# A change to a kernel

A Trainium2 kernel in Tile. Each change is traced through the code before it is run; then its result is given, and at the end why.

## The inputs

From the reference program:

~~~python
D_MODEL = 1024
BATCH = 1
SEQ = 256
DEPTH = 2
N_MIXERS = 2
SB_HEADS = 16
SB_HEAD_DIM = D_MODEL // SB_HEADS
Q_BLOCK = 128
D_RNN = (D_MODEL * 5) // 4
LRU_BLOCKS = 10
LRU_BLOCK_W = D_RNN // LRU_BLOCKS
CONV_W = 4
LRU_C = 8.0
D_FF = ((8 * D_MODEL // 3 + 127) // 128) * 128
N_SUB = 3
MACARON_W = 0.5
EPS = 1e-6
N_SB_LAYERS = (DEPTH + 1) // 2
N_LRU_LAYERS = DEPTH // 2
kernel_name = "hybrid_stickbreak_rglru_macaron_adaln"
_drawn_inputs = setup_inputs
def setup_inputs(seed: int = 0) -> dict:
    key = jax.random.key(seed)
    ks = jax.random.split(key, 24)
    D = D_MODEL
    f32 = jnp.float32
    nrm = lambda k, shape, s: jax.random.normal(k, shape, f32) * s
    x = nrm(ks[0], (BATCH, SEQ, D), 1.0)
    c = nrm(ks[1], (BATCH, D), 1.0)
    mod_w = nrm(ks[2], (DEPTH, D, N_SUB * 3 * D), 0.2 * D ** -0.5)
    mod_b = nrm(ks[3], (DEPTH, N_SUB * 3 * D), 0.05)
    norm_g = 1.0 + nrm(ks[4], (DEPTH, N_SUB, D), 0.02)
    ffn_w_gu = nrm(ks[5], (DEPTH, 2, D, 2 * D_FF), D ** -0.5)
    ffn_w_down = nrm(ks[6], (DEPTH, 2, D_FF, D), D_FF ** -0.5)
    sb_w_qkv = nrm(ks[7], (N_SB_LAYERS, D, 3 * D), D ** -0.5)
    sb_w_o = nrm(ks[8], (N_SB_LAYERS, D, D), D ** -0.5)
    lru_w_in = nrm(ks[9], (N_LRU_LAYERS, D, 2 * D_RNN), D ** -0.5)
    lru_conv_w = nrm(ks[10], (N_LRU_LAYERS, CONV_W, D_RNN), CONV_W ** -0.5)
    lru_conv_b = nrm(ks[11], (N_LRU_LAYERS, D_RNN), 0.02)
    lru_w_r = nrm(ks[12], (N_LRU_LAYERS, LRU_BLOCKS, LRU_BLOCK_W, LRU_BLOCK_W), LRU_BLOCK_W ** -0.5)
    lru_b_r = nrm(ks[13], (N_LRU_LAYERS, D_RNN), 0.1)
    lru_w_i = nrm(ks[14], (N_LRU_LAYERS, LRU_BLOCKS, LRU_BLOCK_W, LRU_BLOCK_W), LRU_BLOCK_W ** -0.5)
    lru_b_i = nrm(ks[15], (N_LRU_LAYERS, D_RNN), 0.1)
    a_c = jax.random.uniform(ks[16], (N_LRU_LAYERS, D_RNN), f32, 0.9, 0.999)
    a0 = a_c ** (1.0 / LRU_C)
    lru_lambda = jnp.log(a0) - jnp.log1p(-a0)
    lru_w_out = nrm(ks[17], (N_LRU_LAYERS, D_RNN, D), D_RNN ** -0.5)
    final_norm_g = 1.0 + nrm(ks[18], (D,), 0.02)
    return {"x": x, "c": c, "mod_w": mod_w, "mod_b": mod_b, "norm_g": norm_g,
            "ffn_w_gu": ffn_w_gu, "ffn_w_down": ffn_w_down,
            "sb_w_qkv": sb_w_qkv, "sb_w_o": sb_w_o,
            "lru_w_in": lru_w_in, "lru_conv_w": lru_conv_w, "lru_conv_b": lru_conv_b,
            "lru_w_r": lru_w_r, "lru_b_r": lru_b_r, "lru_w_i": lru_w_i, "lru_b_i": lru_b_i,
            "lru_lambda": lru_lambda, "lru_w_out": lru_w_out, "final_norm_g": final_norm_g}
def setup_inputs(seed=0):
    import zlib
    import numpy as np
    out = dict(_drawn_inputs(seed))
    spreads = {}
    factors = {'lru_b_r': 8.0, 'lru_b_i': 3.405, 'final_norm_g': 2.909}
    for name, (base, spread) in spreads.items():
        noise = np.random.default_rng([zlib.crc32(name.encode()), seed]).standard_normal(out[name].shape)
        drawn = base * np.exp(spread * noise) if base else spread * noise
        out[name] = __import__('jax').numpy.asarray(drawn.astype(out[name].dtype))
    for name, factor in factors.items():
        out[name] = (out[name] * factor).astype(out[name].dtype)
    return out
~~~

## The kernel

This version passes the check below. Parts that the changes do not touch are left out, as marked.

~~~python
from contextlib import ExitStack
import concourse.bass as bass
import concourse.tile as tile
from concourse import mybir
from concourse._compat import with_exitstack
F32 = mybir.dt.float32
F32R = mybir.dt.float32r
BF16 = mybir.dt.bfloat16
AF = mybir.ActivationFunctionType
ALU = mybir.AluOpType
PSUM = bass.MemoryType.PSUM
P = 128
T = 256
TX = T + 2
D = 1024
KD = D // P
DFF = 2816
NF = DFF // P
DR = 1280
NR = DR // P
NB = NR // 2
S = 384
EPS = 1e-6
NEG = -1e30
LRU_C = 8.0
MAC = 0.5
CH = 2048
HALF = 1024
SQ = 8
NFIRST = 2
ZR = 76
LEAD = 5000.0
LAT0 = 950.0
WARM = 3
SMALL = (0, 7)
OFF_NG = 0
OFF_MB = OFF_NG + 6 * KD
OFF_FG = OFF_MB + 2 * 9 * KD
OFF_CW = OFF_FG + KD
OFF_CB = OFF_CW + 4 * NR
OFF_BR = OFF_CB + NR
OFF_BI = OFF_BR + NR
OFF_LAM = OFF_BI + NR
NPAR = OFF_LAM + NR
TABLES = {
    "silu": "silu_and_others",
    "sqrt": "sqrt_and_others",
    "lnexp": "natural_log_exp_and_others",
    "sig": "sigmoid_and_others",
    "exp": "exp_and_others",
    "gelu": "gelu_apprx_tanh_and_others",
}
TABLE_NS = 1283.0
CELL = P
LOOK, MARGIN = 6, 500.0
class Space:
    def __init__(self, name, cells, view, prev=()):
        self.name, self.cells, self.view, self.prev = name, cells, view, prev
        self.queue, self.head, self.live = [], 0, 0
        self.exclusive = False
        self.last = 0.0
        self.free = [0.0] * cells
    def fit(self, n):
        best = None
        for a in range(self.cells - n + 1):
            part = self.free[a : a + n]
            if None in part:
                continue
            t = max(part)
            if best is None or t < best[0]:
                best = (t, a)
        return best
    def drained(self):
        return self.head == len(self.queue) and self.live == 0
class Buf:
    def __init__(self, space=None, n=1, ap=None, name=""):
        self.space, self.n, self.fixed, self.name = space, n, ap, name
        self.at, self.uses, self.hist, self.all, self.users = None, 0, {}, [], []
    def __call__(self):
        return self.fixed if self.fixed is not None else self.space.view(self.at, self.n)
class Op:
    __slots__ = ("eng", "cost", "fn", "deps", "succ", "left", "ready", "allocs", "bufs", "table", "prio", "nominal",
                 "start", "end", "seq", "soft", "lat", "lead")
LAT = {"PE": 230.0, "ACT": 210.0, "DVE": 170.0, "DMA": 2000.0, "POOL": 200.0}
START = {"PE": 1170.0, "DVE": 2840.0, "ACT": 1960.0, "DMA": 1750.0}
SAME = {"PE": 0.0, "ACT": 140.0, "DVE": 60.0, "DMA": 0.0, "POOL": 100.0}
class Program:
    def __init__(self):
        self.ops, self.loads = [], {}
        self.pe = 0.0
    def op(self, eng, cost, fn, r=(), w=(), after=(), table=None, lat=None, lead=0.0):
        o = Op()
        o.eng, o.cost, o.fn, o.table, o.lat, o.lead = eng, cost, fn, table, lat, lead
        o.deps, o.succ, o.allocs, o.seq = {}, [], [], len(self.ops)
        o.nominal = self.pe if eng == "PE" else None
        if eng == "PE":
            self.pe += cost
            self.last_pe = o
        bufs = set()
        for acc, write in ((r, False), (w, True)):
            for b in acc:
                b, part = b if isinstance(b, tuple) else (b, None)
                bufs.add(b)
                if write and b.space is not None and not b.hist:
                    o.allocs.append(b)
                    b.space.queue.append(b)
                parts = list(b.hist) if part is None else [part, None]
                for q in parts:
                    h = b.hist.get(q)
                    if h is None:
                        continue
                    if h[0] is not None:
                        o.deps[h[0]] = True
                    if write:
                        for x in h[1]:
                            o.deps.setdefault(x, False)
                if write:
                    if part is None:
                        b.hist = {None: [o, []]}
                    else:
                        b.hist[part] = [o, []]
                else:
                    b.hist.setdefault(part, [None, []])[1].append(o)
        for x in after:
            o.deps.setdefault(x, False)
        o.deps.pop(o, None)
        for b in bufs:
            b.uses += 1
            b.users.append(o)
            if b.space is not None and b.space.exclusive:
                for x in b.all:
                    if x.eng != eng:
                        o.deps[x] = True
                b.all.append(o)
        o.bufs = bufs
        self.ops.append(o)
        return o
    @staticmethod
    def lag(a, b, data):
        if a.eng == b.eng:
            return SAME[a.eng] if data else 0.0
        return (a.lat or LAT[a.eng]) if data else 100.0
    def schedule(self):
        ops = self.ops
        for o in ops:
            for d, data in o.deps.items():
                d.succ.append((o, data))
        spaces = {b.space for o in ops for b in o.bufs if b.space is not None}
        for o in ops:
            o.soft = []
        for sp in spaces:
            alloc = {b: o for o in ops for b in o.allocs if b.space is sp}
            j, used = 0, 0
            for i, b in enumerate(sp.queue):
                if i:
                    alloc[sp.queue[i - 1]].soft.append((alloc[b], False))
                while j < len(sp.queue) and used + sp.queue[j].n <= sp.cells:
# ... lines 158 to 165 left out
        for o in reversed(ops):
# ... lines 167 to 169 left out
            for s, held in o.soft:
                p = min(p, s.prio - (o.cost + 100.0 if held else 0.0))
            o.prio = p - o.lead
        for o in ops:
            o.left, o.ready = len(o.deps), 0.0
        free = {e: START.get(e, 0.0) for e in LAT}
        cand = {e: [] for e in LAT}
        for o in ops:
# ... lines 178 to 316 left out
def c_act(n, psum=False, ptr=0):
    return (51.0 if psum else 93.0) + 0.8333 * n + 93.0 * ptr
def c_dve(n):
    return 68.0 + 1.042 * n
def c_mm(n, passes=3):
    return passes * (max(n, 256) / 2.4 + 2.5)
def c_dma(n):
    return n * P * 4 / 360.0 + 20.0
@with_exitstack
def trunk(ctx, tc, xT, cb, par, modw, gu0, gu, wdn, qk, wv, wo, win, wri, wout, out):
    nc = tc.nc
    act, dve, pe, pool, sp = nc.scalar, nc.vector, nc.tensor, nc.gpsimd, nc.sync
    ctx.enter_context(tc.manual_schedule())
    pr = Program()
    const = ctx.enter_context(tc.tile_pool(name="const", bufs=1))
    psum = ctx.enter_context(tc.tile_pool(name="ps", bufs=1, space=PSUM))
    def f32(ap):
        return ap.bitcast(F32)
    def ring(name, n, cols, dt=F32, pl=const):
        tiles = [pl.tile([P, cols], dt, tag=f"{name}{i}", name=f"{name}{i}") for i in range(n)]
        return Space(name, n, lambda at, _: tiles[at]), tiles
    banks, _ = ring("bank", 8, 512, pl=psum)
    banks.exclusive = True
    rawr, _ = ring("raw", 3, CH)
    modr, _ = ring("rawm", 3, D)
    whr, _ = ring("wh", 7, HALF, F32R)
# ... lines 343 to 360 left out
        def view(which):
            def v(at, n):
                enter(k)
                return phase["tiles"][which][:, at * CELL : (at + n) * CELL]
            return v
        ph["spaces"] = tuple(
            Space(f"ph{k}{n}", c, view(i), prev) for i, (n, c) in enumerate((("r", r_cells), ("f", f_cells), ("z", z_cells))))
        phases.append(ph)
        return ph["spaces"]
    def enter(k):
        if phase["now"] == k:
            return
        assert phase["now"] == k - 1
        if phase["stack"] is not None:
            phase["stack"].close()
        st = ExitStack()
        pl = st.enter_context(tc.tile_pool(name=f"ph{k}", bufs=1, reuse_waits="tile"))
        tiles = []
        for n, c, dt in zip("rfz", phases[k]["size"], (F32R, F32, F32R)):
            tiles.append(pl.tile([P, c * CELL], dt, name=f"arena{n}{k}") if c else None)
        phase.update(tiles=tiles, stack=st, now=k)
    def fixed(name, cols, dt=F32):
        return const.tile([P, cols], dt, tag=name, name=name)
    xall = fixed("x", KD * T)
    x = [Buf(ap=xall[:, d * T : (d + 1) * T]) for d in range(KD)]
    cact = Buf(ap=fixed("cact", D))
    pars = Buf(ap=fixed("pars", NPAR))
    eps_t = fixed("eps", 1)
    pool.memset(eps_t, EPS)
    ones = fixed("ones", P)
    pool.memset(ones, 1.0)
    t32 = at[0]
    pool.memset(t32, -1.0)
    pool.affine_select(t32[:, :P], t32[:, :P], [[-1, P]], ALU.is_ge, 0.0, base=0, channel_multiplier=1)
    ntri = fixed("ntri", P, F32R)
    dve.tensor_copy(ntri, t32[:, :P])
    none_ = fixed("none", P, F32R)
    dve.tensor_copy(none_, t32[:, P:])
    ident = fixed("ident", P, BF16)
    mask = fixed("mask", T, BF16)
    pool.affine_select(at[1][:, :P], ones, [[1, P]], ALU.is_equal, 0.0, base=0, channel_multiplier=-1)
    dve.tensor_copy(ident, at[1][:, :P])
    pool.memset(at[2], 0.0)
    for o in (0, P):
        pool.affine_select(at[2][:, o : o + P], at[2][:, o : o + P], [[1, P]], ALU.is_gt, NEG,
                           base=0, channel_multiplier=-1)
    dve.tensor_copy(mask, at[2])
    for t in xbt:
        pool.memset(t[:, 0:4], 0.0)
    lam = Buf(ap=fixed("lam", NR))
    nlam = Buf(ap=fixed("nlam", NR))
    nsp = Buf(ap=fixed("nsp", NR))
    psp = Buf(ap=fixed("psp", NR))
    def col(off, n=1):
        return pars()[:, off : off + n]
    def dma(dst, src, n, w, after=(), lat=None):
        return pr.op("DMA", c_dma(n), lambda: sp.dma_start(dst(), src), w=w, after=after, lat=lat)
    def A(o, i, f, n, r, w, table=None, psum=False, ptr=0, after=(), **kw):
        def fn():
            act.activation(o(), i(), f, **{k: (v() if callable(v) else v) for k, v in kw.items()})
        return pr.op("ACT", c_act(n, psum, ptr), fn, r, w, after, table)
    def V(fn, n, r, w, cost=None, ptr=0, lead=0.0):
        return pr.op("DVE", cost or c_dve(n) + 62.0 * ptr, fn, r, w, lead=lead)
    def load(src, n, name, chain=None, size=HALF):
        raw = Buf(rawr, name=f"raw_{name}")
        part = None
        if chain is None:
            dma(lambda: raw()[:, :n], src, n, [raw])
        res = []
        for a in range(0, n, size):
            m = min(n - a, size)
            if chain is not None:
                part = a
                chain(lambda a=a, m=m: raw()[:, a : a + m], src[:, a : a + m], m, [(raw, a)])
            h, lo = Buf(whr, name=f"wh_{name}"), Buf(wlr, name=f"wl_{name}")
            def fh(h=h, a=a, m=m):
                act.activation(h()[:, :m], raw()[:, a : a + m], AF.Copy)
            def fl(h=h, lo=lo, a=a, m=m):
                dve.tensor_tensor(lo()[:, :m], raw()[:, a : a + m], f32(h()[:, :m]), ALU.subtract)
            pr.op("ACT", c_act(m), fh, [(raw, part)], [h])
            V(fl, m, [(raw, part), h], [lo])
            res.append((h, lo))
        return res
    class Acc:
        def __init__(self, name):
            self.b = Buf(banks, name=name)
            self.started = False
        def group(self, part, o, w, wc, xs, xc, stop, parts=(None,), passes=(0, 1, 2)):
            b = self.b
            start = not self.started
            self.started = True
            wh, wl = w
            xh, xl = xs
            def fn():
                seq = ((wh, xh), (wh, xl), (wl, xh))
                for n, i in enumerate(passes):
                    u, v = seq[i]
                    pe.matmul(o(b()), wc(u()), xc(v()), start=start and n == 0, stop=stop and n == len(passes) - 1,
                              skip_group_check=True)
            n = xs_n[0]
            rd = [wh, wl] + [(t, q) for t in (xh, xl) for q in parts]
            if not start:
                rd.append((b, "start"))
            wr = [(b, part)] + ([(b, "start")] if start else [])
            return pr.op("PE", c_mm(n, len(passes)), fn, rd, wr)
    xs_n = [T]
    def group32(acc, part, o, w, wc, x32, xc, n, stop):
        b = acc.b
        start = not acc.started
        acc.started = True
        pr.op("PE", c_mm(n, 4), lambda: pe.matmul(o(b()), wc(w()), xc(x32()), start=start, stop=stop, skip_group_check=True),
              [w, x32] + ([] if start else [(b, "start")]), [(b, part)] + ([(b, "start")] if start else []))
    def group(acc, part, o, w, wc, xs, xc, n, stop, parts=(None,)):
        xs_n[0] = n
        return acc.group(part, o, w, wc, xs, xc, stop, parts)
    mraw, mfin = {}, {}
    def mod_tile(l, s, w, t, after=(), lat=None):
        key = (l, s, w)
        if key not in mraw:
            mraw[key] = Buf(ap=fixed(f"mr{l}{s}{w}", KD))
            mfin[key] = Buf(ap=fixed(f"mf{l}{s}{w}", KD))
        m = mraw[key]
        raw = Buf(modr)
        load_ = dma(raw, modw[l, (s * 3 + w) * KD + t], D, [raw], after, lat)
        def fn():
            dve.scalar_tensor_tensor(raw(), raw(), 1.0, cact(), ALU.mult, ALU.mult, accum_out=m()[:, t : t + 1])
        V(fn, D, [raw, cact], [raw, (m, t)], lead=0.0 if lat else LEAD)
        return load_
    def mod_final(l, s, w, t0=0, n=KD):
        m, f = mraw[l, s, w], mfin[l, s, w]
        b = OFF_MB + (l * 9 + s * 3 + w) * KD + t0
        rr = [(m, t) for t in range(t0, t0 + n)]
        ww = [(f, t) for t in range(t0, t0 + n)]
        mi = lambda: m()[:, t0 : t0 + n]
        fo = lambda: f()[:, t0 : t0 + n]
        if w == 0:
            V(lambda: dve.tensor_tensor(fo(), mi(), col(b, n), ALU.add), n, rr + [pars], ww)
            return
        V(lambda: dve.tensor_tensor(mi(), mi(), col(b, n), ALU.add), n, rr + [pars], rr)
        if w == 1:
            g = OFF_NG + (l * 3 + s) * KD + t0
            V(lambda: dve.scalar_tensor_tensor(fo(), mi(), 1.0, col(g, n), ALU.add, ALU.mult), n, rr + [pars], ww)
        else:
            wt = MAC if s != 1 else 1.0
            V(lambda: dve.tensor_scalar(fo(), mi(), 1.0, wt, ALU.add, ALU.mult), n, rr, ww)
    def mods(l, s, ws):
        for w in ws:
            for t in range(KD):
                mod_tile(l, s, w, t)
            mod_final(l, s, w)
    ssq, hcur, gcur = {}, {}, {}
    def add_square(gen, d):
        if d == 0:
            q = ssq[gen] = Buf(ssqr)
            A(q, x[d], AF.Square, T, [x[d]], [q])
            return
        q = Buf(sqr)
        A(q, x[d], AF.Square, T, [x[d]], [q])
        a = ssq[gen]
        if gen == "end" and d >= KD - 2:
            ssq[gen] = (a if isinstance(a, tuple) else (a,)) + (q,)
        else:
            V(lambda: dve.tensor_tensor(a(), a(), q(), ALU.add), T, [q, a], [a])
    def rstd(gen):
        qs = ssq.pop(gen)
        qs = qs if isinstance(qs, tuple) else (qs,)
        b = Buf(banks)
        for i, q in enumerate(qs):
            pr.op("PE", c_mm(T, 4), lambda i=i, q=q: pe.matmul(b()[:, :T], ones, q(), start=i == 0, stop=i == len(qs) - 1),
                  [q] + [b] * (i > 0), [b])
        r = Buf(rmsr)
        o = Buf(rstr)
        A(r, lambda: b()[:, :T], AF.Ln, T, [b], [r], table="lnexp", psum=True, ptr=1, bias=eps_t, scale=1.0 / D)
        A(o, r, AF.Exp, T, [r], [o], table="lnexp", scale=-0.5)
        return o
    def scaled(gen, d):
        gs, sh = mfin[gen + (1,)], mfin[gen + (0,)]
        hi, lo = Buf(hxr), Buf(hxr)
        gcur.setdefault(gen, []).append((hi, lo))
        c = slice(d, d + 1)
        shc = lambda: sh()[:, c].to_broadcast([P, 2])
        A(lambda: hi()[:, T:], shc, AF.Copy, 2, [(sh, d)], [(hi, 1)])
        V(lambda: dve.tensor_tensor(lo()[:, T:], shc(), f32(hi()[:, T:]), ALU.subtract), 2, [(sh, d), (hi, 1)], [(lo, 1)])
        A(lambda: hi()[:, :T], x[d], AF.Copy, T, [x[d], (gs, d)], [(hi, 0)], ptr=1, scale=lambda: gs()[:, c])
        V(lambda: dve.scalar_tensor_tensor(lo()[:, :T], x[d](), gs()[:, c], f32(hi()[:, :T]), ALU.mult, ALU.subtract), T,
          [x[d], (gs, d), (hi, 0)], [(lo, 0)], ptr=1)
    def norm_chunk(gen, d, q):
        gs, sh = mfin[gen + (1,)], mfin[gen + (0,)]
        hp, hi, lo = Buf(hpr), Buf(hxr), Buf(hxr)
        hcur.setdefault(gen, []).append((hi, lo))
        c = slice(d, d + 1)
        V(lambda: dve.scalar_tensor_tensor(hp(), x[d](), gs()[:, c], q(), ALU.mult, ALU.mult), T, [x[d], (gs, d), q], [hp], ptr=1)
        A(lambda: hi()[:, :T], hp, AF.Identity, T, [hp, (sh, d)], [hi], ptr=1, bias=lambda: sh()[:, c])
        V(lambda: dve.scalar_tensor_tensor(lo()[:, :T], hp(), sh()[:, c], f32(hi()[:, :T]), ALU.add, ALU.subtract), T,
          [hp, (sh, d), hi], [lo], ptr=1)
    def norm(gen, q):
        for d in range(KD):
            norm_chunk(gen, d, q)
    def down(l, s, nxt, srcs, ys, nlast, hook=None, post=None, n32=0):
        accs = [Acc(f"acc_{l}_{s}_{i}") for i in range(5)]
        place = [(accs[d // 2], d % 2) for d in range(7)] + [(accs[4], 0)]
        gate = mfin[l, s, 2]
        n = len(srcs)
        ws = []
        def step(d, k):
            acc, j = place[d]
            y, yc = ys(k)
            o = lambda b: b[:, j * T : (j + 1) * T]
            if k < 2 * n32:
                c0 = (k % 2) * D + d * P
                group32(acc, j, o, ws[k], lambda u: u[:, c0 : c0 + P], y, lambda v: v[:, yc], T, False)
            else:
                group(acc, j, o, ws[k], lambda u: u[:, d * P : (d + 1) * P], y, lambda v: v[:, yc], T, k == 2 * n - 1)
        def residual(d):
            acc, j = place[d]
            def fn():
                dve.scalar_tensor_tensor(x[d](), acc.b()[:, j * T : (j + 1) * T], gate()[:, d : d + 1], x[d](), ALU.mult,
                                         ALU.add)
            V(fn, T, [(acc.b, j), (gate, d), x[d]], [x[d]], ptr=1)
            add_square(nxt, d)
            if nxt != "end":
                scaled(nxt, d)
            else:
                A(x[d], x[d], AF.Copy, T, [x[d], pars], [x[d]], ptr=1, scale=lambda: col(OFF_FG + d))
        for c in range(n):
            if c < n32:
                raw = Buf(rawr)
                dma(raw, srcs[c], CH, [raw])
                ws += [raw, raw]
            else:
                ws += load(srcs[c], CH, f"dn_{l}_{s}_{c}")
            if hook is not None:
                hook(c)
            if c < n - nlast:
                for d in range(KD):
                    for k in (2 * c, 2 * c + 1):
                        step(d, k)
            if post is not None:
                post(c)
        for ds in ((0, 1), (2, 3), (4, 5), (6,), (7,)):
            for d in ds:
                for k in range(2 * (n - nlast), 2 * n):
                    step(d, k)
            for d in ds:
                residual(d)
    def up(acc, ws, hx_):
        for k in range(KD):
            for g in range(2):
                c0 = (k % 4) * 256 + g * P
                group(acc, (g, 0), lambda b, g=g: b[:, g * T : (g + 1) * T], ws[k // 4],
                      lambda u, c0=c0: u[:, c0 : c0 + P], hx_[k], lambda v: v[:, :T], T, k == KD - 1)
    def up_first(gen, ws, scale=(1.0, 1.0)):
        gx = gcur.pop(gen)
        accs = {}
        for i, w in enumerate(ws):
            if i == 1:
                q = rstd(gen)
            accs[i] = [Acc(f"first_{gen}_{i}_{g}") for g in range(2)]
            for k in range(KD):
                for g in range(2):
                    c0 = (k % 4) * 256 + g * P
                    group(accs[i][g], 0, lambda b: b[:, :TX], w[k // 4], lambda u, c0=c0: u[:, c0 : c0 + P], gx[k],
                          lambda v: v, TX, k == KD - 1, parts=(0, 1))
        def evict(i, g):
            b, t, c = accs[i][g].b, Buf(tr), Buf(bcr)
            V(lambda: dve.tensor_scalar(c()[:, :1], b()[:, T : T + 1], scale[g], None, ALU.mult), 1, [b], [c])
            V(lambda: dve.scalar_tensor_tensor(t(), b()[:, :T], scale[g], q(), ALU.mult, ALU.mult), T, [b, q], [t])
            return t, c, lambda: c()[:, :1]
        norm(gen, q)
        for i in range(len(ws)):
            yield [evict(i, g) for g in range(2)]
    def swiglu_tile(acc, y):
        b = acc.b
        sg, a = Buf(sgr), Buf(ar)
        A(sg, lambda: b()[:, :T], AF.Silu, T, [(b, (0, 0))], [sg], table="silu", psum=True)
        V(lambda: dve.tensor_tensor(a(), b()[:, T:], sg(), ALU.mult), T, [(b, (1, 0)), sg], [a])
        split(y, a, T)
    def split(y, a, n):
        A(y[0], a, AF.Copy, n, [a], [y[0]])
        V(lambda: dve.tensor_tensor(y[1](), a(), f32(y[0]()), ALU.subtract), n, [a, y[0]], [y[1]])
    def ffn(l, s, nxt, hook):
        j = 2 * l + (s == 2)
        R, F, Z = new_phase(2 * NF * 2, 0)
        ys = []
        def tile_out():
            ys.append((Buf(R, 2), Buf(R, 2)))
            return ys[-1]
        if j == 0:
            f0 = SQ
            accs = [Acc(f"g0_{f}") for f in range(SQ)]
            q = rstd((0, 0))
            def early(k, w):
                if k < KD:
                    last[:] = [mod_tile(0, 0, w, k, last, LAT0)]
                    if k == 0 and w == 1:
                        chained(pars, par, NPAR, [pars])
                    mod_final(0, 0, w, k, 1)
            early(0, 1)
            early(0, 0)
            for k in range(KD):
                norm_chunk((0, 0), k, q)
                size = HALF // 2 if k in SMALL else HALF
                done = [0]
                def chain(dst, src, n, w):
                    chained(dst, src, n, w)
                    done[0] += n
                    if done[0] % HALF == 0:
                        early(k + 1, 2 - done[0] // HALF)
                ws = load(gu0[k], CH, f"gu0_{k}", chain, size)
                for f in range(SQ):
                    for g in range(2):
                        i, c0 = divmod((f * 2 + g) * P, size)
                        group(accs[f], (g, 0), lambda b, g=g: b[:, g * T : (g + 1) * T], ws[i],
                              lambda u, c0=c0: u[:, c0 : c0 + P], hcur[0, 0][k], lambda v: v[:, :T], T, k == KD - 1)
            for f in range(SQ):
                swiglu_tile(accs[f], tile_out())
        else:
            f0 = NFIRST
            def first_out(g, gr, gc, u, ur, uc):
                sg, a = Buf(sgr), Buf(ar)
                A(sg, g, AF.Silu, T, [g, gr], [sg], table="silu", ptr=1, bias=gc)
                V(lambda: dve.scalar_tensor_tensor(a(), u(), uc(), sg(), ALU.add, ALU.mult), T, [u, ur, sg], [a], ptr=1)
                split(tile_out(), a, T)
            for (g, gr, gc), (u, ur, uc) in up_first((l, s), [load(gu[j, f], CH, f"gu_{j}_{f}") for f in range(f0)]):
                first_out(g, gr, gc, u, ur, uc)
        for f in range(f0, NF):
            hook(f)
            acc = Acc(f"g_{j}_{f}")
            up(acc, load(gu[j, f], CH, f"gu_{j}_{f}", chained if j == 0 and f == f0 else None), hcur[l, s])
            swiglu_tile(acc, tile_out())
        down(l, s, nxt, [wdn[j, :, 2 * c : 2 * c + 2, :].rearrange("p k d -> p (k d)") for c in range(NF // 2)],
             lambda k: (ys[k], slice(0, T)), 2, lambda c: hook(NF + 2 * c))
    def attention(l, s, nxt, hook):
        R, F, Z = new_phase(ZR, 24, 16)
        A(lam, lambda: col(OFF_LAM, NR), AF.Abs, NR, [pars], [lam], after=[pr.last_pe])
        A(lam, lam, AF.Exp, NR, [lam], [lam], table="lnexp", scale=-1.0)
        A(lam, lam, AF.Ln, NR, [lam], [lam], table="lnexp", bias=1.0)
        V(lambda: dve.tensor_scalar(nlam(), col(OFF_LAM, NR), -1.0, 0.0, ALU.mult, ALU.max), NR, [pars], [nlam])
        V(lambda: dve.tensor_tensor(lam(), lam(), nlam(), ALU.add), NR, [lam, nlam], [lam])
        V(lambda: dve.tensor_scalar(nsp(), lam(), -LRU_C, None, ALU.mult), NR, [lam], [nsp])
        V(lambda: dve.tensor_scalar(psp(), lam(), LRU_C, None, ALU.mult), NR, [lam], [psp])
        vs, qs, zs, ws_, os_, firsts = {}, {}, {}, {}, {}, []
        qz = [(Buf(Z, 4), Buf(Z, 4)) for _ in range(2)]
        def clear(y):
            V(lambda: dve.tensor_scalar(y(), ntri[:, :1].bitcast(F32).to_broadcast([P, 2 * T]), 0.0, None, ALU.mult), 2 * T,
              [], [y])
        for y in qz:
            clear(y[0])
            clear(y[1])
        def v_load(fp):
            vs[fp] = (Acc(f"v{fp}"), load(wv[fp], CH, f"v{fp}"))
        def v_mm(fp, tb):
            acc, w = vs[fp]
            for k in range(KD):
                c0 = (k % 4) * 256
                hh, hl = hcur[l, s][k]
                wh, wl = w[k // 4]
                b = acc.b
                start = not acc.started
                acc.started = True
                def fn(start=start, k=k, hh=hh, hl=hl, wh=wh, wl=wl, c0=c0, b=b):
                    o = b()[:, tb * T : (tb + 1) * T]
                    for n, (u, v) in enumerate(((hh, wh), (hh, wl), (hl, wh))):
                        pe.matmul(o, u()[:, tb * P : (tb + 1) * P], v()[:, c0 : c0 + 256], start=start and n == 0,
                                  stop=k == KD - 1 and n == 2, skip_group_check=True)
                pr.op("PE", c_mm(T), fn, [wh, wl, hh, hl] + ([] if start else [(b, "start")]),
                      [(b, tb)] + ([(b, "start")] if start else []))
        def v_out(fp):
            acc, _ = vs[fp]
            b = acc.b
            y = Buf(R, 4, name=f"vh{fp}"), Buf(R, 4, name=f"vl{fp}")
            rd = [(b, 0), (b, 1)]
            A(y[0], b, AF.Copy, 512, rd, [y[0]], psum=True)
            V(lambda: dve.tensor_tensor(y[1](), b(), f32(y[0]()), ALU.subtract), 512, rd + [y[0]], [y[1]])
            vs[fp] = y
        def q_load(f):
            return load(qk[f], CH, f"qk{f}")
        def q_proj(f):
            if f == 0:
                firsts.append(up_first((l, s), [q_load(i) for i in range(NFIRST)], (0.125, 1.0)))
            q, k = qz[f % 2], (Buf(R, 2, name=f"kh{f}"), Buf(R, 2, name=f"kl{f}"))
            qs[f] = q, k
            places = [(q, e, slice(e * 64, (e + 1) * 64), slice(e * T, (e + 1) * T)) for e in range(2)]
            places = [(0, p) for p in places] + [(1, (k, None, slice(0, P), slice(0, T)))]
            if f < NFIRST:
                def put(t, rd, c, y, e, rows, cols):
                    cc = lambda: c()[rows, :]
                    A(lambda: y[0]()[rows, cols], lambda: t()[rows, :], AF.Identity, T, [t, rd], [(y[0], e)], ptr=1, bias=cc)
                    V(lambda: dve.scalar_tensor_tensor(y[1]()[rows, cols], t()[rows, :], cc(), f32(y[0]()[rows, cols]),
                                                       ALU.add, ALU.subtract), T, [t, rd, (y[0], e)], [(y[1], e)], ptr=1)
                v = next(firsts[0])
                for g, p in places:
                    put(*v[g], *p)
                return
            acc = Acc(f"qk{f}")
            up(acc, q_load(f), hcur[l, s])
            def put2(g, scale, y, e, rows, cols):
                b, rd = acc.b, (acc.b, (g, 0))
                src = lambda: b()[rows, g * T : (g + 1) * T]
                A(lambda: y[0]()[rows, cols], src, AF.Copy, T, [rd], [(y[0], e)], psum=True, scale=scale)
                V(lambda: dve.scalar_tensor_tensor(y[1]()[rows, cols], src(), scale, f32(y[0]()[rows, cols]), ALU.mult,
                                                   ALU.subtract), T, [rd, (y[0], e)], [(y[1], e)])
            for g, p in places:
                put2(g, (0.125, 1.0)[g], *p)
        W2 = 2 * S
        BL = (slice(0, 2 * T), slice(2 * T, W2))
        def late(ap):
            return ap.rearrange("p (e t) -> p e t", e=2)[:, :, P:]
        def scores(f):
            q, k = qs.pop(f)
            zs[f] = Buf(banks), Buf(banks)
            u = Buf(F, 6, name=f"u{f}")
            def block(i):
                b, c = zs[f][i], BL[i]
                n = c.stop - c.start
                def fn():
                    for m, (kk, qq) in enumerate(((0, 0), (0, 1), (1, 0))):
                        v = q[qq]() if i == 0 else late(q[qq]())
                        pe.matmul(b()[:, :n], k[kk]()[:, i * P : (i + 1) * P], v, start=m == 0, stop=False,
                                  skip_group_check=True)
                    diag = b()[:, :n].rearrange("p (e t) -> p e t", e=2)[:, :, :P]
                    pe.matmul(diag, ident, mask.rearrange("p (e t) -> p e t", e=2), start=False, stop=True,
                              skip_group_check=True)
                pr.op("PE", c_mm(n) + c_mm(T, 1), fn, [*q, *k], [b])
                A(lambda: u()[:, c], lambda: b()[:, :n], AF.Abs, n, [b], [(u, i)], psum=True)
            for i in range(2):
                block(i)
            A(u, u, AF.Exp, W2, [u], [u], table="lnexp", scale=-1.0)
            A(u, u, AF.Ln, W2, [u], [u], table="lnexp", bias=1.0)
            def positive(i):
                b, c = zs[f][i], BL[i]
                n = c.stop - c.start
                V(lambda: dve.scalar_tensor_tensor(u()[:, c], b()[:, :n], 0.0, u()[:, c], ALU.max, ALU.add), n,
                  [b, (u, i)], [(u, i)])
            for i in range(2):
                positive(i)
            y = ws_[f] = Buf(R, 6, name=f"sh{f}"), Buf(R, 6, name=f"sl{f}")
            split(y, u, W2)
        def sums(f):
            sp_ = ws_.pop(f)
            w = Buf(F, 6, name=f"w{f}")
            def block(i):
                b, c = zs[f][i], BL[i]
                n = c.stop - c.start
                def fn():
                    for j, p in enumerate(sp_):
                        pe.matmul(b()[:, :n], ntri, p()[:, c], start=False, stop=i == 1 and j == 1, skip_group_check=True)
                    if i == 0:
                        for j, p in enumerate(sp_):
                            pe.matmul(late(b()), none_, p()[:, BL[1]], start=False, stop=j == 1, skip_group_check=True)
                pr.op("PE", c_mm(n, 2) + (c_mm(T, 2) if i == 0 else 0.0), fn, list(sp_), [b])
                A(lambda: w()[:, c], lambda: b()[:, :n], AF.Exp, n, [b], [(w, i)], table="lnexp", psum=True)
            for i in range(2):
                block(i)
            zs.pop(f)
            y = os_[f] = Buf(R, 6, name=f"wh{f}"), Buf(R, 6, name=f"wl{f}")
            split(y, w, W2)
        def values(f):
            wh, wl = os_.pop(f)
            vh, vl = vs[f // 2]
            b = Buf(banks)
            def fn():
                for tb in range(2):
                    vc = slice(tb * T + (f % 2) * P, tb * T + (f % 2 + 1) * P)
                    o = b() if tb == 0 else late(b())
                    for i, (u, v) in enumerate(((vh, wh), (vh, wl), (vl, wh))):
                        pe.matmul(o, u()[:, vc], v()[:, BL[tb]], start=tb == 0 and i == 0, stop=i == 2,
                                  skip_group_check=True)
            pr.op("PE", c_mm(512) + c_mm(T), fn, [vh, vl, wh, wl], [b])
            oh, ol = os_[f] = Buf(R, 2, name=f"oh{f}"), Buf(R, 2, name=f"ol{f}")
            for e in range(2):
# ... lines 832 to 836 left out
        def v_proj(fp):
            v_load(fp)
            for tb in range(2):
                v_mm(fp, tb)
            v_out(fp)
# ... lines 842 to 851 left out
        def tail(c):
            if c == 0:
                values(6)
                sums(7)
            if c == 1:
                values(7)
        down(l, s, nxt, [wo[:, 2 * c : 2 * c + 2, :].rearrange("p k d -> p (k d)") for c in range(4)],
             lambda k: (os_[k], slice(0, T)), 2, lambda c: hook(8 + c), tail)
    def rglru(l, s, nxt):
        N32 = 1
        R, F, Z = new_phase(8 * (NB - N32), 86)
        xc, rr, th, gt, sig, wg, firsts = {}, {}, {}, {}, [], {}, []
        def of(t, n):
            return t[n // 2], n % 2, slice((n % 2) * T, (n % 2 + 1) * T)
        def conv(n, evict):
            xb = Buf(xbr)
            evict(n % 2, xb)
            if n % 2 == 0:
                xc[n // 2] = Buf(F, 4)
            c, e, cs = of(xc, n)
            V(lambda: dve.tensor_scalar(c()[:, cs], xb()[:, 1 : 1 + T], col(OFF_CW + n), col(OFF_CB + n), ALU.mult,
                                        ALU.add), T, [xb, pars], [(c, e)], ptr=2)
            for tap in range(1, 4):
                V(lambda tap=tap: dve.scalar_tensor_tensor(c()[:, cs], xb()[:, 1 + tap : 1 + tap + T],
                                                           col(OFF_CW + tap * NR + n), c()[:, cs], ALU.mult, ALU.add), T,
                  [xb, pars, (c, e)], [(c, e)], ptr=1)
        def gates(n):
# ... lines 879 to 888 left out
            for g in range(2):
                c0 = (n % 4) * 256 + g * P
                b, start = acc.b, g == 0
                pr.op("PE", c_mm(T, 4), lambda g=g, c0=c0, start=start: pe.matmul(
                    b()[:, g * T : (g + 1) * T], w()[:, c0 : c0 + P], c()[:, cs], start=start, stop=True,
                    skip_group_check=True), [w, (c, e)] + ([] if start else [(b, "start")]),
# ... lines 895 to 900 left out
            sig.append(A(lambda: t()[:, cs], lambda: r()[:, cs], AF.Tanh, T, [(r, e), psp], [(t, e)], table="sig", ptr=1,
                         scale=lambda: psp()[:, n : n + 1]))
            V(lambda: dve.tensor_tensor(c()[:, cs], c()[:, cs], i(), ALU.mult), T, [(c, e), i], [(c, e)])
        def xb_proj(n2):
            if n2 == 0:
# ... lines 906 to 908 left out
                def evict(e, xb):
                    t, rd, c = ts[e]
                    A(lambda: xb()[:, 4:], t, AF.Identity, T, [t, rd], [xb], ptr=1, bias=c)
# ... lines 912 to 914 left out
                def evict(e, xb):
                    A(lambda: xb()[:, 4:], lambda: acc.b()[:, e * T : (e + 1) * T], AF.Copy, T, [(acc.b, (e, 0))], [xb],
                      psum=True)
            for e in range(2):
                conv(2 * n2 + e, evict)
        def gate_proj(n2):
            acc = Acc(f"gt{n2}")
            up(acc, load(win[0, n2], CH, f"gt{n2}"), hcur[l, s])
            b = acc.b
            g = gt[n2] = Buf(F, 4)
            A(g, b, AF.Copy, 2 * T, [(b, (0, 0)), (b, (1, 0))], [g], psum=True)
# ... lines 926 to 934 left out
        def decay(n2):
            r, t, q = rr[n2], th[n2], Buf(F, 4)
            for e in range(2):
                n, cs = 2 * n2 + e, slice(e * T, (e + 1) * T)
                exps.append(A(lambda cs=cs: r()[:, cs], lambda cs=cs: r()[:, cs], AF.Exp, T, [(r, e), nsp], [(r, e)],
                              table="exp", ptr=1, scale=lambda n=n: nsp()[:, n : n + 1], after=sig))
            A(q, r, AF.Square, 2 * T, [(r, 0), (r, 1)], [q])
            tt = [(t, 0), (t, 1)]
            V(lambda: dve.scalar_tensor_tensor(t(), q(), 1.0, t(), ALU.add, ALU.mult), 2 * T, [q] + tt, tt)
        def scan(n2):
            r, t, c = rr[n2], th[n2], xc[n2]
            tt, cc = [(t, 0), (t, 1)], [(c, 0), (c, 1)]
            sqs.append(A(t, t, AF.Sqrt, 2 * T, tt, tt, table="sqrt", after=exps))
            V(lambda: dve.tensor_tensor(c(), c(), t(), ALU.mult), 2 * T, cc + tt, cc)
            for e in range(2):
                cs = slice(e * T, (e + 1) * T)
                V(lambda cs=cs: dve.tensor_tensor_scan(t()[:, cs], r()[:, cs], c()[:, cs], 0.0, ALU.mult, ALU.add), T,
                  [(c, e), (r, e)], [(t, e)])
        def output(n2):
            g, t = gt[n2], th[n2]
            A(g, g, AF.Gelu_apprx_tanh, 2 * T, [g], [g], table="gelu", after=sqs)
            tt = [(t, 0), (t, 1)]
            V(lambda: dve.tensor_tensor(t(), t(), g(), ALU.mult), 2 * T, tt + [g], tt)
            if n2 < N32:
                y = t
# ... lines 960 to 975 left out
    def final():
        q = rstd("end")
        def put(d0, n):
            o = xall[:, d0 * T : (d0 + n) * T].rearrange("p (d t) -> p d t", d=n)
            V(lambda: dve.tensor_tensor(o, o, q().unsqueeze(1).to_broadcast([P, n, T]), ALU.mult), n * T,
              x[d0 : d0 + n] + [q], x[d0 : d0 + n])
            pr.op("DMA", c_dma(n * T), lambda: sp.dma_start(out[:, d0 : d0 + n, :], o), x[d0 : d0 + n], [])
        for d0, n in ((0, 1), (1, 1), (2, 2), (4, 2), (6, 1), (7, 1)):
            put(d0, n)
    last = []
    def chained(dst, src, n, w):
        last[:] = [dma(dst, src, n, w, last, LAT0)]
    def first_loads():
        warm = Buf(banks)
        for i in range(WARM):
            pr.op("PE", 4 * 107.0, lambda: pe.matmul(warm()[:, :P], ones, ones, start=True, stop=True), [], [warm])
        c, b = Buf(modr), [Buf(banks), Buf(banks)]
        total = Buf(ssqr)
        def square(d):
            p, q = [total if d + i == 0 else Buf(sqr if i else hpr) for i in range(2)]
            A(p, x[d], AF.Square, T, [x[d]], [p])
            if d in (0, KD - 2):
                V(lambda: dve.tensor_tensor(q(), x[d + 1](), x[d + 1](), ALU.mult), T, [x[d + 1]], [q])
            else:
                A(q, x[d + 1], AF.Square, T, [x[d + 1]], [q])
            def add(a, b):
                V(lambda: dve.tensor_tensor(a(), a(), b(), ALU.add), T, [a, b], [a])
# ... lines 1003 to 1005 left out
            else:
                if d:
                    add(total, p)
                add(total, q)
        last[:] = [pr.op("DMA", 450.0, lambda: sp.dma_start(c()[:1, :], cb), [], [c], lat=LAT0 - 440.0)]
        for h in range(2):
            cs = slice(h * 512, (h + 1) * 512)
            pr.op("PE", 4 * 427.0, lambda h=h, cs=cs: pe.matmul(b[h]()[:, :], ones[:1, :], c()[:1, cs], start=True,
                                                                stop=True), [c], [b[h]])
            A(lambda cs=cs: cact()[:, cs], b[h], AF.Silu, 512, [b[h]], [(cact, h)], table="silu", psum=True)
        for d in range(0, KD, 2):
            o = xall[:, d * T : (d + 2) * T].rearrange("p (d t) -> p d t", d=2)
# ... lines 1018 to 1025 left out
    def hook(ph):
        r, lo, hi = rate[ph]
        done = [0.0]
        def fn(pos):
            if pos < lo:
                return
            done[0] += r * (pos - done[1] if len(done) > 1 else 1)
            done[1:] = [pos]
            while todo and (done[0] >= 1.0 or (pos >= hi and len(parts) * KD - len(todo) < due[ph])):
                done[0] -= 1.0
                key, t = todo.pop(0)
                mod_tile(*key, t, after=[pr.last_pe])
                if t == KD - 1:
                    mod_final(*key)
        return fn
    ffn(0, 0, (0, 1), hook(0))
    attention(0, 1, (0, 2), hook(1))
# ... lines 1043 to 1047 left out
    final()
    order = pr.schedule()
    trunk.estimate = max(o.end for o in order)
    trunk.order = order
    for o in order:
        for t in pr.loads.get(o, []):
            act.preload_act_table_set(TABLES[t])
        o.fn()
    phase["stack"].close()
def _layout(i):
    import numpy as np
    def cols(v):
        return np.asarray(v).reshape(-1, P).T
# ... lines 1061 to 1082 left out
_INS = ["xT", "cb", "par", "modw", "gu0", "gu", "wdn", "qk", "wv", "wo", "win", "wri", "wout"]
def kernel(**inputs):
# ... lines 1085 to 1090 left out
    for name in _INS:
        a = laid[name]
        arrays[f"in_{name}"] = a
        args.append(nc.dram_tensor(f"in_{name}", a.shape, mybir.dt.from_np(a.dtype), kind="ExternalInput").ap())
    args.append(nc.dram_tensor("out_0", (P, KD, T), F32, kind="ExternalOutput").ap())
# ... lines 1096 to 1101 left out
~~~

## The check

Each version is built for the chip and then run in the instruction-level simulator with its race detector on. The run must end, and the outputs must be finite and agree with the reference within bounds. A version can fail by a data race, a semaphore race, a deadlock, NaN or inf, wrong values, a read of memory that it has not written, or a refusal by the build. The simulator fills memory that was never written with NaN and refuses most reads of bytes that still belong to an earlier tile. Tile gives a tile its slot at its first write; tiles of one tag take their slots in the order in which the code first writes them, while other ready work may be reordered; a deadlock over slots is found when the kernel is built.

## Change 1, to the kernel above

~~~diff
--- before.py
+++ after.py
@@ -29,7 +29,7 @@
 SQ = 8
 NFIRST = 2
 ZR = 76
-LEAD = 5000.0
+LEAD = {(0, 2): 5000.0}
 LAT0 = 950.0
 WARM = 3
 SMALL = (0, 7)
@@ -484,7 +484,7 @@
         load_ = dma(raw, modw[l, (s * 3 + w) * KD + t], D, [raw], after, lat)
         def fn():
             dve.scalar_tensor_tensor(raw(), raw(), 1.0, cact(), ALU.mult, ALU.mult, accum_out=m()[:, t : t + 1])
-        V(fn, D, [raw, cact], [raw, (m, t)], lead=0.0 if lat else LEAD)
+        V(fn, D, [raw, cact], [raw, (m, t)], lead=LEAD.get((l, s), 0.0))
         return load_
     def mod_final(l, s, w, t0=0, n=KD):
         m, f = mraw[l, s, w], mfin[l, s, w]
@@ -702,8 +702,7 @@
         vs, qs, zs, ws_, os_, firsts = {}, {}, {}, {}, {}, []
         qz = [(Buf(Z, 4), Buf(Z, 4)) for _ in range(2)]
         def clear(y):
-            V(lambda: dve.tensor_scalar(y(), ntri[:, :1].bitcast(F32).to_broadcast([P, 2 * T]), 0.0, None, ALU.mult), 2 * T,
-              [], [y])
+            pr.op("POOL", 600.0, lambda: pool.memset(f32(y()), 0.0), [], [y])
         for y in qz:
             clear(y[0])
             clear(y[1])
~~~

### Trace

1. The diff, in order.
 - Hunk 1: `LEAD = 5000.0` becomes `LEAD = {(0, 2): 5000.0}`, a host-side dict.
 - Hunk 2: in `mod_tile` the lead goes from `0.0 if lat else LEAD` to `LEAD.get((l, s), 0.0)`. It reaches only `o.lead`, the priority of a DVE op on `modr`, `cact` and `mraw`.
 - Hunk 3: `clear` becomes a POOL op, `pool.memset(f32(y()), 0.0)`, with cost 600. It writes the four `qz` buffers, each 4 cells of Z (4·128 = 512 = 2·T columns, F32R). The read of `ntri` goes.

2. Is any other use of `LEAD` arithmetic on a float? In the printed text it occurs only at its definition and in `mod_tile`. `V(..., lead=...)` passes it to `pr.op`, and `o.prio = p - o.lead` receives 5000.0 or 0.0. The key is `(l, s)`, both integers: the calls `mod_tile(0, 0, w, k, last, LAT0)` give 0.0 as before with `lat` set; `(0, 2)` gives 5000.0; every other key now gives 0.0. The types hold.

3. Can the changed priorities break an order? Priority picks among ready ops; `left = len(o.deps)` still gates each op. For `mod_tile(0,1,0,0)`: the DMA writes `raw`, the DVE op reads and writes `raw` and part `(m, t)`, and `mod_final` reads those parts. The edges are unchanged. Slots of `modr` (3 tiles) are allocated in queue order, enforced by `soft` edges in priority and by the space's `head`. Could a lower priority starve a slot and stop the list scheduler? A ready DVE op with lower priority is still picked when the rest run out or block on it. The picking code, `possible`, `guess` and `wait_for`, is left out, so the exact order cannot be formed; the printed priority pass takes the minimum over successors, so consumers pull producers forward.

4. Does the engine name "POOL" exist in the scheduler? `LAT` has "POOL": 200.0 and `SAME` has "POOL": 100.0. `START` lacks it, but `free = {e: START.get(e, 0.0) for e in LAT}` gives 0.0. `cand = {e: [] for e in LAT}` includes POOL. `lag` uses `LAT[a.eng]` and `SAME[a.eng]`. The table and load paths concern ACT. Lines 178 to 316 could enumerate engines elsewhere, but that is unseen. No other printed `pr.op("POOL", ...)` exists, though the tables carry its entries.

5. Is the memset operand legal? `y()` is `space.view(at, n)`, a slice `tiles[which][:, at*128:(at+4)*128]` of the Z arena in F32R. `f32(ap)` is `ap.bitcast(F32)`, the same width, [128, 512]. It is SBUF, so GpSimd may write it; the PSUM ban is not met. `pool.memset` of fp32 tiles is used above with `eps_t`, `ones` and `at[2]`.

6. Does the F32R matmul accept bytes written as F32? In the old `clear`, DVE wrote `y()` with the F32R output type. A matmul with an F32R operand reads `q` in `scores`: `v = q[qq]()`, moving operand, against `k[kk]()`, F32R. The producer of the off-diagonal half now is an F32 memset through a bitcast view. Would the builder demand an F32R-rounded producer? The printed code shows a pointed avoidance: `none_` is filled as `dve.tensor_copy(none_, t32[:, P:])`, from a memset F32 scratch, rather than memset directly; `ntri` likewise; and old `clear` multiplies `ntri` by 0.0 merely to obtain zeros of type F32R. However, raw weights: `group32` uses F32 tiles with F32 matmul, 4 passes, and every F32R tile (`whr`, `hi`, `lo`, arena R) is written by ACT or DVE with F32R output. No printed F32R matmul operand comes from an F32 write. The suspicion stays open: the detour suggests a builder rule on rounding of F32R inputs, while the Trainium skill does not say. Zero is exact in either format, so values would not differ.

7. Are the clears ordered? Each clear is the first writer of its `Buf`, so it allocates from Z: 4 buffers × 4 cells = 16 = `new_phase(ZR, 24, 16)`. The later `put` writes `(y[0], e)`; `parts = [part, None]` finds the clear under `None`, a data dependency; `scores` reads `*q` whole. Tile adds the hardware semaphores, POOL to ACT and DVE.

8. Does `enter(k)` get triggered properly? `v` calls `enter(k)` when the op is emitted; phase 1 must follow phase 0. POOL has nothing else to do, so the clears may be scheduled as early as Z's `prev` allows.

 Z has `prev`, and ffn(0,0)'s `new_phase(2 * NF * 2, 0)` passes no z, so its Z has 0 cells. `Space` carries `prev` and `drained()` waits for all earlier users; the gating lines are left out, but they act on spaces and not on the engine, as for the DVE clear.

9. Is partial overwrite of values right? `q` rows e·64..e·64+63 in columns e·T are written; the other quadrants remain 0.0. Values match the old ones.

10. Weighing: the priority hunk keeps all edges and the clears keep dependencies, space and values. The one exposed point is the F32 memset feeding F32R matmuls, step 6, which would be met at build before any run. Since every printed F32R operand is produced as F32R, with a deliberate detour for constants, a builder refusal is somewhat likelier than a pass; the forecast is a refusal, without certainty.

Verdict before the run: the build refuses it (chance of passing: 47 in 100).

### Result

The version passed the check.

## Why change 1 passed

A near version was refused by the build:

~~~text
AssertionError: memset: ap has dtype dt.float32r, which MEMSET cannot write (the compiler back end fails NEFF generation with NCC_IXCG864, an ISA check); memset a float32 bitcast of the access pattern instead, ap.bitcast(dt.float32), which fills it with the constant's float32 bits (a float32r matmul truncates the low 12 mantissa bits of whatever the tile holds)
  line 1096, in kernel: trunk(tc, *args)
  line 1054, in trunk: o.fn()
  line 705, in <lambda>: pr.op("POOL", 600.0, lambda: pool.memset(y(), 0.0), [], [y])
~~~

From that version to this one:

~~~diff
--- before.py
+++ after.py
@@ -703,5 +703,5 @@
         qz = [(Buf(Z, 4), Buf(Z, 4)) for _ in range(2)]
         def clear(y):
-            pr.op("POOL", 600.0, lambda: pool.memset(y(), 0.0), [], [y])
+            pr.op("POOL", 600.0, lambda: pool.memset(f32(y()), 0.0), [], [y])
         for y in qz:
             clear(y[0])
~~~

The riskiest place is the new fill of the `qz` buffers. They lie in the Z arena, created with dtype `F32R` by `zip("rfz", phases[k]["size"], (F32R, F32, F32R))`. A memset cannot write float32r: the near version's `pool.memset(y(), 0.0)` was refused with exactly that message, at the `pr.op("POOL", ...)` line. The two versions differ only in `f32(y())`, and `f32` is `ap.bitcast(F32)`, so the access pattern becomes float32 over the same bytes. The message itself names this form as the permitted one and adds that a float32r matmul truncates the low 12 mantissa bits of whatever the tile holds. Zero has none, so `scores` reads exact zeros. The rule comes from the message.

The rest holds as well. Each clear is the first writer of its `Buf`, so it takes the cells; the later writes of `(y[0], e)` and `(y[1], e)` and the whole-buffer read `[*q, *k]` depend on it through `hist[None]`. Memory is SBUF, which GpSimd may write. In the printed lines `LEAD.get((l, s), 0.0)` reaches only `o.prio`, never `o.deps`.

On a chip. No chip run of this version is shown, and a pass in the simulator leaves that open.

The trace in hindsight. Step 6 went wrong, and step 10 rested on it. It asked whether the builder "demand[s] an F32R-rounded producer" and took the detours through `ntri` and `none_` as a sign of such a rule. The detours fit a narrower one: a memset may not write float32r itself. The trace leaned on the wider rule without checking what `f32(...)` in the changed line was for: the bitcast to F32 on the written operand is the deliberate way round a dtype limit of the instruction, and step 5 had already found the F32 fill legal. That zero is unaffected by rounding, which step 6 noted, removed the only value risk. The detour alone could not separate the two rules, so even odds were fair and the lean to a refusal was not. Step 4's `START` and `LAT` reading stands, as do steps 2, 7 and 9. Step 3's fear of starvation did not show in this run.

To carry over. When a fill of a float32r tile moves to memset, check that the written access pattern is bitcast to float32 and that the constant is exact after float32r truncation; 0.0 is.
